# A change to a kernel

A Trainium2 kernel in raw Bass. Each change is traced through the code before it is run; then its result is given, and at the end why.

## The inputs

From the reference program:

~~~python
D_MODEL = 1024
BATCH = 1
SEQ = 512
DEPTH = 2
N_MIXERS = 2
PLE_DIM = 256
ATT_HEADS = 16
ATT_HEAD_DIM = 64
ATT_WIDTH = ATT_HEADS * ATT_HEAD_DIM
QUERY_BLOCK = 128
REC_HEADS = 8
REC_KEY_DIM = 128
REC_VAL_DIM = 128
REC_WIDTH = REC_HEADS * REC_KEY_DIM
REC_VWIDTH = REC_HEADS * REC_VAL_DIM
CHUNK = 64
N_ATT_LAYERS = (DEPTH + 1) // 2
N_REC_LAYERS = DEPTH // 2
EPS = 1e-6
DEPTH_2 = 1
HEAD_DIM = 64
N_HEADS_A = 8
N_HEADS_B = 8
WIDTH_A = N_HEADS_A * HEAD_DIM
WIDTH_B = N_HEADS_B * HEAD_DIM
ROPE_DIM = HEAD_DIM // 4
ROPE_THETA = 500000.0
IDX_HEADS = 8
IDX_DIM = 64
TOPK_MAX = 256
BLOCK_Q = 128
D_FF = 4 * D_MODEL
IN_SPLITS = (WIDTH_A, WIDTH_A, WIDTH_A,
             WIDTH_B, WIDTH_B, WIDTH_B,
             IDX_HEADS * IDX_DIM, IDX_DIM,
             IDX_HEADS,
             D_MODEL, D_MODEL)
IN_COLS = sum(IN_SPLITS)
_drawn_inputs = setup_inputs
def setup_inputs(seed=0):
    out = dict(first_inputs(seed))
    for name, value in second_inputs(seed + 1).items():
        if name != "x":
            out[name + "_2"] = value
    return out
def setup_inputs(seed=0):
    import zlib
    import numpy as np
    out = dict(_drawn_inputs(seed))
    spreads = {}
    factors = {'b_ada_2': 4.807, 'g_post_mix_2': 3.677, 'g_pre_ffn_2': 3.712, 'g_post_ffn_2': 3.82}
    for name, (base, spread) in spreads.items():
        noise = np.random.default_rng([zlib.crc32(name.encode()), seed]).standard_normal(out[name].shape)
        drawn = base * np.exp(spread * noise) if base else spread * noise
        out[name] = __import__('jax').numpy.asarray(drawn.astype(out[name].dtype))
    for name, factor in factors.items():
        out[name] = (out[name] * factor).astype(out[name].dtype)
    return out
~~~

## The kernel

This version passes the check below. Parts that the changes do not touch are left out, as marked.

~~~python
from contextlib import ExitStack
import numpy as np
import concourse.bass as bass
from concourse import mybir
P = 128
T = 512
TT = T // P
D = 1024
KT = D // P
G = 512
HD = 64
NEG = -3.0e38
# ... lines 13 to 21 left out
GATE_A = [3, 7, 0, 4, 1, 5, 2, 6]
GATE_B = [3, 7, 0, 4, 1, 5, 2, 6]
TREE = {4: 0, 8: 128, 16: 192, 32: 224, 64: 240, 128: 248}
KOFF = [0, 128, 384, 768]
REC_UNITS = [(0, 1), (2, 3), (4, 5), (6, 7), (8,), (9, 10), (11, 12), (13,)]
# ... lines 27 to 33 stand in the diff
I32 = mybir.dt.int32
ALU = mybir.AluOpType
ACT = mybir.ActivationFunctionType
AX = mybir.AxisListType
TV = "DDDDAADDADDAA"
# ... lines 39 to 44 left out
STAGES = [
    ("tv0", "AAAA", 2, 0, 0), ("v0", "AAAA", 2, 0, 0), ("fl0", "A", 0, 0, 0), ("q0", "A" * 8, 4, 0, 0), ("ka0", "AAAA", 2, 0, 0),
    ("kb0", "AAAAA", 2, 0, 0), ("ada_c", "A", 0, 0, 0), ("g0", "", 4, 0, 0),
# ... lines 48 to 70 left out
PRODUCTS = [("B11", "A11", 1), ("T1", "S1", 5), ("B22", "S4", 3), ("T3", "S3", 7), ("B21", "A12", 2), ("T2", "S2", 6), ("T4", "A22", 4)]
LAST_OF_K0, LAST_OF_K1 = 2 * 3 + 1, 2 * 4 + 1
def tiles_done(step):
    return (STK_AHEAD + sum(a + b for a, b in STK_DENSE[:step + 1])) // KT
def gate_bank(l, m):
# ... lines 76 to 81 stand in the diff
    def __init__(self, eng, sem):
        self.eng, self.sem, self.n = eng, sem, 0
    def mark(self, ins):
        self.n += 1
# ... lines 86 to 88 left out
    def after(self, ins):
        self.mark(ins)
        self.wait()
def build(nc, a):
    ctx = ExitStack()
    with ctx:
# ... lines 95 to 101 left out
        at = {x: slots_at + 4 * 4096 * j for j, x in enumerate("ABCD")}
        slot = {x: slots[:, 4096 * j:4096 * j + 4096] for j, x in enumerate("ABCD")}
        feat = {x: slot[x][:, :].rearrange("p (k t) -> p k t", k=KT) for x in "ABCD"}
        tok = {x: slot[x][:, :].rearrange("p (t d) -> p t d", t=TT) for x in "ABCD"}
# ... lines 106 to 125 left out
        grow = sb("gain_row", [P, D])
        mask_at = nc.sbuf_base
        mask = sb("causal_mask", [P, T])
        ident = sb("ident", [P, P])
# ... lines 130 to 159 left out
        tok_p = slot["C"][:, 0:1024].rearrange("p (t d) -> p t d", t=TT)
        junk = [slot["C"][:, 2048 + D * j:3072 + D * j] for j in range(2)]
        mod_rows = slot["C"][0:48, 1024:1152]
# ... lines 163 to 169 left out
        strict_neg = grow[:, 0:P]
        t_at = {1: at["C"], 2: at["C"] + 8192, 3: at["D"], 4: at["D"] + 8192}
# ... lines 172 to 186 left out
        def product_sum(j, m):
            if j in (2, 3):
                return tok["B"][:, m, (j - 2) * G:(j - 1) * G]
            if j in (4, 5):
                return tok["B"][:, 2 + m, (j - 4) * G:(j - 3) * G]
            return feat["A"][:, {1: 0, 6: 2, 7: 4}[j] + m, :]
        stk_att = [slot["A"][:, 1024 * (r + 1):1024 * (r + 2)].rearrange("p (e c) -> p e c", e=2) for r in range(3)]
        stk_home = [tok["C"][:, 2 * r:2 * r + 2, 0:G] for r in range(2)]
# ... lines 195 to 203 left out
        r_tree = wl[:, 0:4, :].rearrange("p a (b c) -> p (a b) c", b=2)
        r_kt = [wl[:, 4 + e, 0:384] for e in range(2)]
        r_st = [[wl[:, 4 + e, 384:512]] + [wl[:, 6, (2 * e + j) * P:(2 * e + j + 1) * P] for j in range(2)] for e in range(2)]
        r_junk = wl[:, 7, 0:2 * P]
# ... lines 208 to 214 stand in the diff
        ps = ctx.enter_context(nc.psum_tensor("banks", [P, 8, 512], F32))
        w_landed = [sem(f"w_landed{s}") for s in range(SLOTS)]
        w_split, w_ready, w_free = sem("w_split"), sem("w_ready"), sem("w_free")
        bank_full, free = sem("bank_full"), {"A": sem("free_act"), "D": sem("free_dve")}
# ... lines 219 to 222 left out
        S = {}
        def sg(name):
            if name not in S:
                S[name] = sem(name)
            return S[name]
# ... lines 228 to 265 left out
        for name, count in (("v0", 1), ("q0", 2), ("ka0", 1)):
# ... lines 267 to 269 left out
        by_tiles("g0")
# ... lines 271 to 305 left out
        def _(sp):
# ... lines 307 to 332 left out
            first = [2 * D, 2 * D + G, 0, G, D, D + G]
            for k in range(2):
                sp.dma_start(x_cols[:, k, :], a["c_x_cols"][k * P:k * P + P, :]).then_inc(sg(f"first_in{k}"), 16)
                s = slot_of() if k == 0 else 0
                sp.dma_start(raw[0][:, k, :], win0[k * P:k * P + P, first[0]:first[0] + G]).then_inc(sg(f"first_in{k}"), 16)
# ... lines 338 to 403 left out
        def _(pool):
# ... lines 405 to 463 left out
        def _(pe):
# ... lines 465 to 523 left out
            def groups(name, count, kinds, skip=0, **kw):
                n0, c0 = BASE[name][0] + 4 * skip, BASE[name][1] + 2 * skip
                for g in range(count):
                    group(n0 + 4 * g, c0 + 2 * g, kinds, **kw)
            def turn(n, t, src, ready):
                pe.wait_ge(*ready)
                for b in range(2):
                    wait_bank(n + b)
                    for k in range(4):
                        f = (4 * b + k) * P
                        tr = pe.transpose(bank(n + b)[:, k * P:k * P + P], src[:, t, f:f + P], ident[:, :])
                    tr.then_inc(bank_full, 1)
            def first_turns(name, ready):
                for t in range(2):
                    turn(BASE[name][0] + TV_T[t], t, tok["D"], (ready, t + 1))
            def norm_and_values(name, ready):
                n0, c, _, _ = BASE[name]
                def part(m, ch, k0=0, kn=4):
# ... lines 542 to 546 left out
                for ch in range(2):
                    for m in range(2):
# ... lines 549 to 553 left out
                        if (ch, m) == (1, 1):
                            part(1, 1, 0, 1)
                            turn(n0 + TV_T[2], 2, tok["D"], (ready, 3))
                            part(1, 1, 1, 3).then_inc(bank_full, 1)
                        elif ch == 1:
                            part(m, ch).then_inc(bank_full, 1)
                        else:
                            part(m, ch)
                turn(n0 + TV_T[3], 3, tok["D"], (ready, 4))
                for m in range(2, 4):
                    pe.wait_ge(*emptied(n0 + TV_T[m] + 1))
                    wait_bank(n0 + TV_V[m])
                    mm = part(m, 0)
                    if m == 3:
                        mm.then_inc(w_free, 1)
                    part(m, 1).then_inc(bank_full, 1)
            def beside(x, tile, k):
                c = BASE[x][1] + tile // 2
                cut = slice(tile % 2 * P, tile % 2 * P + P)
                if k == 0:
                    pe.wait_ge(sg(x + "_free"), tile + 1)
                    pe.wait_ge(w_ready, c - 1)
                w_h, w_l = beside_h[c % SLOTS][:, k, cut], beside_l[c % SLOTS][:, k, cut]
                pe.matmul(ps[:, 7, :], w_h, xh[:, k, :], start=k == 0, stop=False)
                pe.matmul(ps[:, 7, :], w_h, xl[:, k, :], start=False, stop=False)
                mm = pe.matmul(ps[:, 7, :], w_l, xh[:, k, :], start=False, stop=k == 7)
                if k == 7:
                    mm.then_inc(sg(x + "_full"), 1)
# ... lines 582 to 584 left out
            def attention_scores(x, bias, q_of, k_of, t):
                i, r = divmod(t, 3)
                if t >= 2:
                    pe.wait_ge(sg(x + "_max"), rows_of_steps(t - 2))
                for q, c in ATT_ROWS[r]:
                    kw = (q + 1) * P
                    banks = [ps[:, 2 * (t % 2) + e, c:c + kw] for e in range(2)]
                    for e in range(2):
                        hs = slice(HD * e, HD * e + HD)
                        mm = pe.matmul(banks[e], q_of(i)[hs, q * P:q * P + P], k_of(i)[hs, 0:kw], start=True, stop=not bias)
                        if not bias and (q, c) == ATT_ROWS[r][-1]:
                            mm.then_inc(sg(x + "_scores"), 1)
                    if bias:
                        for e in range(2):
                            hs = slice(HD * e, HD * e + HD)
                            mm = pe.matmul(banks[e], sel_neg[hs, 2 * i + e:2 * i + e + 1].broadcast_to([HD, P]), bias_k[hs, 0:kw],
# ... lines 601 to 607 stand in the diff
                def turns(t):
                    pe.wait_ge(sg(x + "_norm"), rows_of_steps(t))
                    for e in range(2):
                        for c in range(0, ATT_COLS[t % 3], P):
                            mm = pe.transpose(ps[:, 4 + e, c:c + P], probs[e][t % 3][:, c:c + P], ident[:, :])
                    mm.then_inc(sg(x + "_turned"), 1)
                def sums(t):
                    i, r = divmod(t, 3)
                    if r == 0 and i >= 1:
                        pe.wait_ge(sg(x + "_out"), i)
                    pe.wait_ge(sg(x + "_evac"), t + 1)
                    for q, c in ATT_ROWS[r]:
                        for j in range(q + 1):
                            for e in range(2):
                                mm = pe.matmul(ps[HD * e:HD * e + HD, 6, q * P:q * P + P], v_of(j, 2 * i + e),
                                               turned[:, e, c + j * P:c + j * P + P], start=j == 0, stop=j == q)
                    if r == 2:
                        mm.then_inc(sg(x + "_summed"), 1)
                def units(n):
# ... lines 627 to 635 stand in the diff
                    if t + 2 < steps:
                        scores(t + 2)
                    turns(t)
                    if ahead and t == steps - 1:
                        ahead()
                    units(dense[t + 1])
                sums(steps - 1)
# ... lines 643 to 661 left out
            def row_of_roots(ch, m):
                if ch == 0 and m == 0:
                    pe.wait_ge(const_in, 16)
                    pe.wait_ge(*emptied(n0))
                    for t in range(TT):
                        mm = pe.matmul(ps[:, 0, t * P:t * P + P], stat[:, 32 + t:33 + t].broadcast_to([P, P]), ident[:, :], start=True, stop=True)
                    mm.then_inc(sg("row_full"), 1)
            groups("v0", 1, False, between=row_of_roots)
# ... lines 670 to 695 left out
            picks = ident[:, :].rearrange("p (q r) -> p r q", q=4)
            for c in range(4):
                mm = pe.matmul(bank(n)[:, 8 * c:8 * c + 8], ada_rows[:, c * P:c * P + P], picks[:, 0:2, :], start=True, stop=True)
            mm.then_inc(bank_full, 1)
            of_fox = (lambda i: feat["A"][:, i, :]), (lambda i: feat["B"][:, i, :])
            def first_fox_scores():
                all_banks_free("outa0")
# ... lines 703 to 710 stand in the diff
                       between=last_pair_turned if l else None)
                if l == 0:
                    pe.wait_ge(sg("g0_free"), KT + 1)
                n = BASE[f"pt{l}"][0]
                pe.wait_ge(sg("p_in"), 16 * (l + 1))
                for k in range(2):
                    wait_bank(n + k)
                    for t in range(TT):
                        tr = pe.transpose(bank(n + k)[:, t * P:t * P + P], tok_p[:, t, k * P:k * P + P], ident[:, :])
                    tr.then_inc(bank_full, 1)
                if l == 1:
# ... lines 722 to 724 left out
                    pe.transpose(bank(n)[:, 0:P], small[:, 0:P], ident[:, :]).then_inc(bank_full, 1)
                groups(f"outb{l}", 1, False, act_h=yh, act_l=yl)
                n0, c0, _, _ = BASE[f"mid{l}"]
# ... lines 728 to 733 left out
                group_by_halves(BASE[f"pg{l}"][0] + 4, BASE[f"pg{l}"][1] + 2, xh, xl, last=gate_bank(l, 7),
                                ahead_of_last=lambda: first_turns(f"tv{l + 1}", sg(f"tv{l + 1}_xn")))
            def turn_output(i, e, b):
                pe.wait_ge(sg("rec_out"), 2 * i + (e + 1))
                for j in range(TT):
                    mm = pe.transpose(ps[:, b, j * P:j * P + P], tok["D"][:, j, (2 * i + e) * P:(2 * i + e + 1) * P], ident[:, :])
# ... lines 740 to 766 left out
            for i in range(4):
                q_, k_ = [feat["A"][:, 2 * i + e, :] for e in range(2)], [feat["C"][:, 2 * i + e, :] for e in range(2)]
                if i < 2:
                    pe.wait_ge(sg("f_ready"), 2 if i == 0 else KT)
                for s in range(8):
# ... lines 772 to 774 left out
                    for e in range(2):
# ... lines 776 to 782 left out
                        for j in range(TT):
                            for b in range(0, P, w if s < 6 else 2 * w):
                                ks, qs = j * P + b, j * P + b + (w if s > 5 else 0)
                                mm = pe.matmul(ps[b:b + w, e, j * w:j * w + w], k_[e][:, ks:ks + w], q_[e][:, qs:qs + w],
# ... lines 787 to 803 left out
                for e in range(2):
                    v0 = (2 * i + e) * P
# ... lines 806 to 810 left out
                for e in range(2):
                    v0 = (2 * i + e) * P
# ... lines 813 to 829 left out
            n, c, _, _ = BASE["qi2"]
# ... lines 831 to 849 left out
            n, c, _, _ = BASE["vb2"]
            for m in range(TT):
# ... lines 852 to 862 left out
                for q in range(1, TT):
                    kw = (q + 1) * P
# ... lines 865 to 904 left out
            def stick_output(t):
# ... lines 906 to 909 left out
                for q, c in STK_ROWS[r]:
                    for j in range(q + 1):
                        for e in range(2):
                            v0 = G + i * P + HD * e
# ... lines 914 to 917 left out
            dense = [0]
# ... lines 919 to 937 left out
            n0, c0, _, _ = BASE["merge2"]
# ... lines 939 to 948 left out
            n0, c, _, _ = BASE["norm3"]
# ... lines 950 to 974 left out
            n, c, _, _ = BASE["ffn"]
# ... lines 976 to 1008 left out
        def _(act):
            A = Chain(act, act_self)
            highs = [0]
            def high(c):
# ... lines 1013 to 1017 left out
                act.activation(wh[s][:, 0:kn, :], raw[s][:, 0:kn, :], ACT.Copy).then_inc(w_split, 1)
            def high_after(name, d=0):
                high(BASE[name][1] + d + 2)
            def empty(n, dst, func=ACT.Copy, **kw):
                act.wait_ge(bank_full, n + 1)
                act.activation(dst, ps[:, n % 8, :], func, **kw).then_inc(free["A"], 1)
# ... lines 1024 to 1027 left out
            def square(name, src, total, to=None):
# ... lines 1029 to 1032 left out
                act.activation(to, src, ACT.Square, scale=1.0 / 32.0, accum_out=total).then_inc(sg(name + "_squared"), 1)
                squares.append((sg(name + "_squared"), 1 + sum(x[0] is sg(name + "_squared") for x in squares)))
            def add_eps(name, x):
                act.wait_ge(*squares[-1])
                act.activation(x, x, ACT.Identity, bias=eps).then_inc(sg(name + "_eps"), 1)
            def root(name, dst, x, bias):
                act.wait_ge(*squares[-1])
                act.activation(dst, x, ACT.Sqrt, bias=bias).then_inc(sg(name + "_root"), 1)
# ... lines 1041 to 1043 left out
            def turned(name, n, t):
                for b in range(2):
                    act.wait_ge(bank_full, n + b + 1)
                    act.activation(xh[:, 4 * b:4 * b + 4, t * P:t * P + P], ps[:, (n + b) % 8, :].rearrange("p (k c) -> p k c", k=4),
                                   ACT.Copy).then_inc(sg(name + "_hi"), 1)
# ... lines 1049 to 1069 left out
            def out_and_ple(l):
                if l == 0:
                    act.wait_ge(sg("fox_out"), 8)
                act.dma_start(tok_p, a["p"][l, 0].rearrange("(t p) d -> p t d", p=P)).then_inc(sg("p_in"), 16)
                if l == 1:
                    act.wait_ge(sg("post0"), TT)
                    act.dma_start(grow[:, :], a["norm_post"][1].partition_broadcast(P)).then_inc(sg("gain_row_in"), 16)
# ... lines 1077 to 1083 left out
                for k in range(2):
                    act.wait_ge(bank_full, n + k + 1)
                    act.activation(p_h[:, k, :], ps[:, (n + k) % 8, :], ACT.Copy).then_inc(sg(f"pt{l}_hi"), 1)
                if l == 1:
                    n = BASE["modt"][0]
                    act.wait_ge(bank_full, n + 1)
                    act.activation(mod_rows, ps[0:48, n % 8, 0:P], ACT.Copy).then_inc(free["A"], 1)
# ... lines 1091 to 1107 left out
                if l == 0:
                    act.dma_start(g_row, a["norm_pre"][1].partition_broadcast(P)).then_inc(sg("rows_in"), 16)
                else:
                    act.wait_ge(sg("mod_out"), 16)
                    act.dma_start(g_row, mods.ap()[1].partition_broadcast(P)).then_inc(sg("rows_in"), 16)
                    act.dma_start(s_row, mods.ap()[0].partition_broadcast(P)).then_inc(sg("rows_in"), 16)
                    act.dma_start(wki, a["c_w_ki"].rearrange("p (k n) -> p k n", k=KT)).then_inc(const_in, 16)
                n0, _, u0, _ = BASE[f"pg{l}"]
                name = f"tv{l + 1}"
                def gate(m):
                    empty_to_ev(gate_bank(l, m), u0 + m, ACT.Sigmoid)
                def square_of_half(m):
                    half, t = divmod(m, 4)
# ... lines 1121 to 1123 left out
                high_after(f"pg{l}", 0)
                for m in range(8):
                    if m == 4:
                        high_after(f"pg{l}", 2)
                    if m == 7:
                        turned(name, BASE[name][0] + TV_T[0], 0)
                        turned(name, BASE[name][0] + TV_T[1], 1)
                        high_after(f"pg{l}", 3)
                    gate(m)
                    if m == 1:
                        high_after(f"pg{l}", 1)
# ... lines 1135 to 1143 left out
                norm_and_values(name, (lambda m: tok["D"][:, m, 0:G]) if l == 0 else (lambda m: tok["C"][:, m, 0:G]))
            def beside(x, tile, dst):
                act.wait_ge(sg(x + "_full"), tile + 1)
                act.activation(dst, ps[:, 7, :], ACT.Copy).then_inc(sg(x + "_free"), 1)
            def attention(x, pairs, side, dense, probs, turned, emptied, first_tile_early=False, ahead_of_last=None):
                steps = 3 * pairs
                def exps(t):
                    for e in range(2):
                        for q, c in ATT_ROWS[t % 3]:
                            x_, k = probs[e][t % 3][:, c:c + (q + 1) * P], 2 * q + e
                            exped[0] += 1
                            act.wait_ge(sg(x + "_max"), exped[0])
                            act.activation(x_, x_, ACT.Exp, scale=-1.0, bias=nmax[:, k:k + 1], accum_out=esum[:, k:k + 1])\
                               .then_inc(sg(x + "_exp"), 1)
                def gate_tiles(last):
                    for tile in range(moved[0], last):
                        if ahead_of_last and tile == KT - 1:
                            ahead_of_last()
                        emptied(tile)
                        if tile % 2:
                            high_after(side, tile // 2)
                    moved[0] = max(moved[0], last)
                exped, moved = [0], [0]
                exps(0)
                exps(1)
                for t in range(steps):
                    if t > 0:
                        gate_tiles(tiles_behind(dense, t - 1))
                    act.wait_ge(sg(x + "_turned"), t + 1)
                    w = ATT_COLS[t % 3]
                    act.activation(turned[:, :, 0:w], ps[:, 4:6, 0:w], ACT.Copy).then_inc(sg(x + "_evac"), 1)
                    if t == 0 and first_tile_early:
                        gate_tiles(tiles_behind(dense, 0))
                    if t + 2 < steps:
                        exps(t + 2)
                gate_tiles(KT)
                act.wait_ge(sg(side + "_free"), KT + 1)
            def gate_of_fox(tile):
                g, th = feat["A"][:, tile, :], feat["B"][:, tile, :]
                act.wait_ge(sg("g0_full"), tile + 1)
                act.activation(g, ps[:, 7, :], ACT.Copy, scale=0.5).then_inc(sg("g0_free"), 1)
                act.wait_ge(sg("g0_free"), tile + 2)
                act.activation(th, g, ACT.Tanh).then_inc(sg("g0_tanh"), 1)
# ... lines 1187 to 1189 left out
            for k in range(KT):
                act.wait_ge(sg(f"first_in{k if k < 2 else k // 2 + 1}"), 32 if k % 4 < 2 else 16)
                act.activation(xh[:, k, :], x_cols[:, k, :], ACT.Copy, scale=gain0[:, k:k + 1]).then_inc(sg("first_hi"), 1)
                if k % 4 == 2:
                    act.wait_ge(w_landed[k // 4], 16)
                act.activation(wh[k // 4][:, k % 4, :], raw[k // 4][:, k % 4, :], ACT.Copy).then_inc(sg("first_hi"), 1)
            highs[0] = 2
            act.dma_start(ident[:, :], a["c_ident"]).then_inc(const_in, 16)
            A.after(act.activation(stat[:, 40:48], c_col, ACT.Silu))
# ... lines 1199 to 1205 stand in the diff
            for m in range(TT):
                square("tv0", h[:, m, :], stat[:, 8 + m:9 + m], to=tok["A"][:, m, :])
                root("tv0", stat[:, 32 + m:33 + m], stat[:, 8 + m:9 + m], eps)
            high(3)
            act.wait_ge(sg("tv0_inv"), TT)
            for m in range(TT):
                empty(BASE["tv0"][0] + m, tok["C"][:, m, 0:G], scale=stat[:, 32 + m:33 + m])
            high_after("v0", 0)
            for m in range(TT):
                empty(BASE["v0"][0] + m, tok["C"][:, m, G:D], scale=stat[:, 32 + m:33 + m])
            high_after("v0", 1)
            n = BASE["fl0"][0]
            act.wait_ge(sg("fl_split"), 1)
            empty(n, feat["B"][:, 6, :], ACT.Identity, bias=bfc)
# ... lines 1220 to 1222 left out
            A.after(act.activation(feat["B"][:, 7, :], feat["B"][:, 7, :], ACT.Exp, scale=-1.0))
            act.activation(feat["B"][:, 7, :], feat["B"][:, 7, :], ACT.Ln, bias=1.0).then_inc(sg("fl_ln"), 1)
            act.preload_act_table_set("exp_and_others")
            empty_groups("q0", 2, lambda m: feat["A"][:, m, :], scale=HD ** -0.5)
            act.wait_ge(sg("fox_bias"), 1)
            empty_groups("ka0", 1, lambda m: feat["B"][:, m, :])
            high_after("kb0", 0)
            for m in range(4):
                empty(kb0_bank(m), feat["B"][:, 4 + m, :])
                if m == 1:
                    empty(ADA_ROWS, ada_rows)
                    act.sem_inc(sg("g0_free"), 1)
            n = BASE["ada_c"][0]
            act.wait_ge(bank_full, n + 1)
# ... lines 1237 to 1243 stand in the diff
            empty_groups("v1", 1, lambda m: tok["D"][:, m, G:D])
            n0, _, u0, _ = BASE["fq1"]
            for m in range(8):
                if m % 4 == 0:
                    high_after("fq1", m // 2)
                empty_to_ev(n0 + m, u0 + m, ACT.Sigmoid)
                if m % 4 == 3:
                    high_after("fq1", m // 2)
# ... lines 1252 to 1255 left out
            act.activation(ada_rows, ps[:, BASE["ada_l"][0] % 8, :], ACT.Copy).then_inc(sg("rows_moved"), 1)
# ... lines 1257 to 1260 left out
            def far(i, e, s):
                w = 1 << s - 1
                act.wait_ge(sg("lev_used"), 16 * i + (2 * s + e + 1))
                for b in range(0, P, 2 * w):
                    ins = act.activation(chunked(r_sc[e], slice(b, b + w), b + w, w), chunked(ps[:, e, 0:TT * w], slice(b, b + w), 0, w), ACT.Copy)
                ins.then_inc(sg("far_kept"), 1)
            act.wait_ge(sg("r_cleared"), 1)
            for i in range(4):
                beside("g1", 2 * i, gate1(2 * i))
                for e in range(2):
                    act.wait_ge(sg("lev_kept"), 12 * i + (e + 11))
                    for b in range(0, P, 32):
                        ins = act.activation(chunked(r_sc[e], slice(b, b + 32), b, 32), chunked(r_near[e], slice(b, b + 32), 0, 32), ACT.Copy)
# ... lines 1274 to 1277 left out
                for e in range(2):
                    act.wait_ge(sg("kd_turned"), 2 * i + (e + 1))
                    act.activation(r_kt[e], ps[:, 3 + e, 0:384], ACT.Copy).then_inc(sg("kd_copied"), 1)
                beside("g1", 2 * i + 1, gate1(2 * i + 1))
                high_after("g1", i)
                for e in range(2):
                    act.wait_ge(sg("rec_full"), 2 * i + (e + 3))
                    for j in range(TT):
                        act.activation(r_junk[:, (4 * e + j) % 2 * P:(4 * e + j) % 2 * P + P], ps[:, 3 + e, j * P:j * P + P],
                                       ACT.Square, accum_out=stat2[:, i * 8 + 4 * e + j:i * 8 + 4 * e + j + 1])\
# ... lines 1288 to 1290 left out
                act.activation(r, r, ACT.Sqrt, bias=eps, scale=1.0 / P).then_inc(sg("o_root"), 1)
# ... lines 1292 to 1295 left out
                for e in range(2):
                    for j in range(TT):
                        ins = act.activation(tok["D"][:, j, (2 * i + e) * P:(2 * i + e + 1) * P], ps[:, 3 + e, j * P:j * P + P],
                                             ACT.Copy, scale=stat2[:, i * 8 + 4 * e + j:i * 8 + 4 * e + j + 1])
# ... lines 1300 to 1304 left out
            def rope_out(g):
                for hh in range(2):
                    act.dma_start(rows_of_heads(straight, g, hh, 0, 16), feat["B"][HD * hh:HD * hh + 16, 4 * g:4 * g + 4, :])\
                       .then_inc(sg("rope_out"), 16)
                    for f in (0, 8):
                        act.dma_start(rows_of_heads(swapped, g, hh, f, 8), feat["B"][HD * hh + 8 - f:HD * hh + 16 - f, 4 * g:4 * g + 4, :])\
                           .then_inc(sg("rope_out"), 16)
            def rope_rows_back(g):
                act.wait_ge(sg("rope_out"), 96 * (g + 1))
                for j, x in enumerate((straight, swapped)):
# ... lines 1315 to 1318 left out
            def roped_back(g):
                act.wait_ge(sg("roped_out"), 16 * (g + 1))
                for hh in range(2):
                    act.dma_start(feat["B"][HD * hh:HD * hh + 16, 4 * g:4 * g + 4, :], rows_of_heads(turned_by_rope, g, hh, 0, 16))\
# ... lines 1323 to 1333 left out
            n, _, u, _ = BASE["qi2"]
# ... lines 1335 to 1342 left out
            for m in range(TT):
# ... lines 1344 to 1346 left out
                for j in range(6):
# ... lines 1348 to 1351 left out
                    kw = (j // 2 + 2) * P
                    act.activation(idx_r[b % 4][:, 0:kw], ps[:, (n + 7 * m + j + 1) % 8, 0:kw], ACT.Relu).then_inc(free["A"], 1)
# ... lines 1354 to 1403 left out
            for t in range(STK_STEPS):
# ... lines 1405 to 1412 left out
                act.activation(stk_turned[:, :, 0:w], ps[:, 4:6, 0:w], ACT.Copy).then_inc(sg("stk_moved"), 1)
# ... lines 1414 to 1423 left out
            n0, _, u0, _ = BASE["merge2"]
# ... lines 1425 to 1436 left out
            act.dma_start(grow[:, :], mods.ap()[2].partition_broadcast(P)).then_inc(sg("gain_row_in"), 16)
            act.dma_start(g_row3, mods.ap()[4].partition_broadcast(P)).then_inc(sg("rows_in"), 16)
            act.dma_start(s_row3, mods.ap()[3].partition_broadcast(P)).then_inc(sg("rows_in"), 16)
# ... lines 1440 to 1451 left out
            def high_by_tiles(k0):
# ... lines 1453 to 1456 left out
                for k in (k0, k0 + 1):
                    act.activation(wh[s][:, k, :], raw[s][:, k, :], ACT.Copy).then_inc(sg("n3_hi"), 1)
# ... lines 1459 to 1478 left out
            act.dma_start(grow[:, :], mods.ap()[5].partition_broadcast(P)).then_inc(sg("gain_row_in"), 16)
            n, c, u, _ = BASE["norm3"]
# ... lines 1481 to 1484 left out
            n, c, u, _ = BASE["ffn"]
            def high_of_t(j, made):
                act.wait_ge(sg("t_made"), made)
                act.activation(t_high[j][:, :, :], t_raw[j][:, :, :], ACT.Copy).then_inc(w_split, 1)
            def high_of_first_columns(c):
# ... lines 1490 to 1493 left out
                act.activation(by_k_h[s][:, :, 0, :], by_k_r[s][:, :, 0, :], ACT.Copy).then_inc(w_split, 1)
            def high_of_y(i):
                act.wait_ge(sg("sums_made"), i + 1)
                left, right, sums = y_parts(0)
                act.activation(sums, y_parts(2)[2], ACT.Copy).then_inc(sg("y_hi"), 1)
                act.activation(right, ev[:, 2:4, :], ACT.Copy).then_inc(sg("y_hi"), 1)
                act.activation(left, ev[:, 0:2, 0:2 * P], ACT.Copy).then_inc(sg("y_hi"), 1)
            for i in range(1, 9):
                if i < 8:
# ... lines 1503 to 1512 left out
                    if i == 7:
                        for m in range(4):
                            act.wait_ge(sg("last_squared"), m + 1)
                            act.activation(xh[:, m, :], ev[:, m, :], ACT.Copy).then_inc(sg("last_hi"), 1)
# ... lines 1517 to 1530 left out
        def _(dve):
# ... lines 1532 to 1561 left out
                V.mark(dve.tensor_tensor(tok["D"][:, t, cut], h[:, t, cut], g[:, cut], ALU.mult))
# ... lines 1563 to 1570 left out
            def first_half(l):
                n = BASE[f"outa{l}"][0]
                dve.wait_ge(sg("gain_row_in"), 16 * (l + 1))
                for m in range(TT):
                    dve.wait_ge(sg(f"outa{l}_squared"), m + 1)
                    dve.tensor_tensor(tok["B"][:, m, 0:G], ps[:, (n + m) % 8, :], grow[:, 0:G], ALU.mult).then_inc(free["D"], 1)
            def gain_of_second_half(l, m):
# ... lines 1578 to 1582 left out
                dve.reciprocal(stat[:, 12 + m:13 + m], stat[:, 12 + m:13 + m]).then_inc(free["D"], 1)
# ... lines 1584 to 1590 left out
            def out_and_ple(l):
# ... lines 1592 to 1595 left out
                    dve.tensor_tensor(p_l[:, k, :], ps[:, (n + k) % 8, :], p_h[:, k, :].bitcast(F32), ALU.subtract).then_inc(free["D"], 1)
# ... lines 1597 to 1600 left out
                n0, _, u0, _ = BASE[f"pg{l}"]
# ... lines 1602 to 1651 left out
            def attention(x, pairs, strip, probs, output, ahead, gate=None, split=None):
                steps = 3 * pairs
                def maxima(t):
                    for e in range(2):
                        dve.wait_ge(sg(x + "_scores"), 2 * t + (e + 1))
                        for q, c in ATT_ROWS[t % 3]:
                            kw, k = (q + 1) * P, 2 * q + e
                            dve.tensor_tensor_reduce(probs[e][t % 3][:, c:c + kw], ps[:, 2 * (t % 2) + e, c:c + kw], strip(q), -1.0,
                                                     -NEG, ALU.add, ALU.min, nmax[:, k:k + 1]).then_inc(sg(x + "_max"), 1)
                def normalised(t):
                    ks = [2 * q + e for q, _ in ATT_ROWS[t % 3] for e in range(2)]
                    a, b = min(ks), max(ks) + 1
                    dve.wait_ge(sg(x + "_exp"), rows_of_steps(t))
                    V.after(dve.reciprocal(rsum[:, a:b], esum[:, a:b]))
                    for q, c in ATT_ROWS[t % 3]:
                        for e in range(2):
                            x_, k = probs[e][t % 3][:, c:c + (q + 1) * P], 2 * q + e
                            dve.tensor_scalar(x_, x_, rsum[:, k:k + 1], None, ALU.mult).then_inc(sg(x + "_norm"), 1)
                maxima(0)
                ahead(0)
                normalised(0)
                maxima(1)
                ahead(1)
                normalised(1)
                ahead(2)
                for t in range(steps):
                    if t + 2 < steps:
                        maxima(t + 2)
                    done = t // 3 - 1 if t % 3 == 0 and t > 0 else None
                    if done is not None:
                        if gate:
                            gate(done)
                        output(done)
                    if 0 < t < steps - 1:
                        normalised(t + 1)
                    if split and done is not None:
                        split(done)
                if gate:
                    gate(pairs - 1)
                ahead(3)
                output(pairs - 1)
                if split:
                    split(pairs - 1)
            def gated_output_of_fox(i):
                g, w = feat["A"][:, i, :], feat["B"][:, i, :]
                dve.wait_ge(sg("fox_summed"), i + 1)
                V.after(dve.tensor_tensor(w, ps[:, 6, :], g, ALU.mult))
                dve.sem_inc(sg("fox_out"), 1)
            def gate_of_fox(i):
                g, w = feat["A"][:, i, :], feat["B"][:, i, :]
                dve.wait_ge(sg("g0_tanh"), i + 1)
                V.after(dve.scalar_tensor_tensor(out=g, in0=w, scalar=1.0, in1=g, op0=ALU.add, op1=ALU.mult))
            def split_of_fox(i):
                w = feat["B"][:, i, :]
                V.after(dve.tensor_copy(yh[:, i, :], w))
                dve.tensor_tensor(yl[:, i, :], w, yh[:, i, :].bitcast(F32), ALU.subtract).then_inc(sg("fox_split"), 1)
# ... lines 1708 to 1711 left out
            def modulation(first, last):
                for n in range(first, last):
# ... lines 1714 to 1727 left out
            def modulation_columns(first, last, sums):
                V.after(dve.tensor_tensor(modc[:, first:last], modc[:, first:last], sums, ALU.add))
# ... lines 1730 to 1755 left out
            for m in range(TT):
                dve.wait_ge(sg("tv0_root"), m + 1)
                dve.reciprocal(stat[:, 32 + m:33 + m], stat[:, 32 + m:33 + m]).then_inc(sg("tv0_inv"), 1)
# ... lines 1759 to 1772 left out
            for m in range(TT):
                x, x_h, x_l = (y[:, 4:8, m * P:m * P + P] for y in (x_cols, xh, xl))
                dve.wait_ge(bank_full, BASE["v0"][0] + m + 1)
                V.after(dve.tensor_copy(x_h, x))
                dve.tensor_tensor(x_l, x, x_h.bitcast(F32), ALU.subtract).then_inc(sg("x_lo"), 1)
            dve.wait_ge(sg("x_lo"), 16)
            V.after(dve.tensor_copy(lbc[:, 0:2, :], lb_in))
            V.after(dve.tensor_tensor(lbc[:, 2, :], lbc[:, 0, :], lbc[:, 1, :], ALU.max))
            dve.tensor_tensor(lbc[:, 3, :], lbc[:, 0, :], lbc[:, 2, :], ALU.subtract)
# ... lines 1782 to 1789 stand in the diff
            V.after(dve.reciprocal(lbc[:, 1, :], lbc[:, 0, :]))
            V.after(dve.tensor_tensor(lbc[:, 3, :], lbc[:, 3, :], lbc[:, 1, :], ALU.mult))
            V.after(dve.tensor_tensor(lbc[:, 4, :], lbc[:, 4, :], lbc[:, 1, :], ALU.mult))
            V.after(dve.tensor_tensor(lbc[:, 1, :], lbc[:, 3, :], lbc[:, 4, :], ALU.add))
            V.after(dve.tensor_tensor(lbc[:, 1, :], lbc[:, 1, :], lbc[:, 3, :], ALU.subtract))
# ... lines 1795 to 1799 left out
            n0, _, u0, _ = BASE["fq1"]
            for m in range(8):
# ... lines 1802 to 1804 left out
                V.after(dve.tensor_scalar(feat["C"][:, m, :], e, lbc[:, 5, m:m + 1], lbc[:, 0, m:m + 1], ALU.mult, ALU.add))
# ... lines 1806 to 1819 left out
            dve.sem_inc(free["D"], 1)
# ... lines 1821 to 1823 left out
            def invert(i):
                dve.wait_ge(sg("o_root"), i + 1)
                dve.reciprocal(stat2[:, 8 * i:8 * i + 8], stat2[:, 8 * i:8 * i + 8]).then_inc(sg("o_inverse"), 1)
# ... lines 1827 to 1836 left out
            for i in range(4):
                q_, k_ = [feat["A"][:, 2 * i + e, :] for e in range(2)], [feat["C"][:, 2 * i + e, :] for e in range(2)]
# ... lines 1839 to 1899 left out
            n, _, u, _ = BASE["qi2"]
            ki_sin, turned = feat["A"][:, 4, :], ps[:, (n + 9) % 8, :].rearrange("p (t c) -> p t c", t=TT)
# ... lines 1902 to 1905 left out
            dve.sem_inc(free["D"], 3)
            V.after(dve.tensor_tensor(ki_raw, ki_raw, ki_sin, ALU.add))
            dve.sem_inc(sg("roped"), 1)
            def index_sums(m):
                for j in range(6):
                    b, q, hh = 6 * m + j, j // 2 + 1, 2 * m + j % 2
                    kw = (q + 1) * P
# ... lines 1913 to 1925 left out
            def choose(q, first=0, last=TOPK // 8):
                kw = (q + 1) * P
# ... lines 1928 to 1999 left out
                        dve.tensor_copy(feat["D"][:, 3 + 4 * j, :], ev[:, j, :]).then_inc(sg("gb2_moved"), 1)
            stick_split(3)
            n0, _, u0, s0 = BASE["merge2"]
# ... lines 2003 to 2011 left out
                        V.after(dve.tensor_tensor(e, e, feat["D"][:, GATE_B[k], :], ALU.mult))
# ... lines 2013 to 2064 left out
            n, c, u, _ = BASE["ffn"]
# ... lines 2066 to 2100 left out
                        dve.sem_inc(free["D"], 1)
# ... lines 2102 to 2117 left out
                dve.tensor_tensor(y, y, ps[:, (n + m) % 8, :], ALU.add).then_inc(free["D"], 1)
            dve.wait_ge(sg("gain_row_in"), 64)
            for t in range(TT):
                dve.wait_ge(*emptied(n + t))
                V.after(dve.tensor_tensor(tok["D"][:, t, 0:G], tok["B"][:, t, 0:G], grow[:, 0:G], ALU.mult))
# ... lines 2123 to 2126 left out
                dve.tensor_tensor(y, y, ps[:, (n + m) % 8, :], ALU.add).then_inc(free["D"], 1)
                dve.wait_ge(*emptied(n + m))
                V.mark(dve.tensor_tensor(tok["D"][:, t, G:D], y, grow[:, G:D], ALU.mult))
            def last_rows(t, c0, c1):
                dve.scalar_tensor_tensor(out=h[:, t, c0:c1], in0=tok["D"][:, t, c0:c1], scalar=stat[:, 12 + t:13 + t], in1=h[:, t, c0:c1],
                                         op0=ALU.mult, op1=ALU.add).then_inc(sg("final"), 1)
# ... lines 2133 to 2204 left out
~~~

## The check

Each version is built for the chip and then run in the instruction-level simulator with its race detector on. The run must end, and the outputs must be finite and agree with the reference within bounds. A version can fail by a data race, a semaphore race, a deadlock, NaN or inf, wrong values, a read of memory that it has not written, or a refusal by the build. The simulator fills memory that was never written with NaN and refuses most reads of bytes that still belong to an earlier tile.

## Change 1, to the kernel above

~~~diff
--- before.py
+++ after.py
@@ -27,7 +27,9 @@
 ATT_ROWS = [[(1, 0), (0, 256)], [(2, 0)], [(3, 0)]]
 ATT_COLS = [384, 384, 512]
 ATT_COUNT = [4, 6, 8]
-FOX_DENSE = [5, 3] + 5 * [3, 2, 3] + 8 * [2]
+FOX_AHEAD = 5
+FOX_DENSE = [(2, 1), (2, 2), (2, 2), (5, 3), (5, 3), (2, 2), (2, 2), (5, 3)] + 4 * [(2, 2)]
+FOX_TWOS = len(FOX_DENSE)
 TOP_DENSE = [5, 3] + 3 * [4, 4, 8] + [4, 4]
 F32 = mybir.dt.float32
 F32R = mybir.dt.float32r
@@ -76,6 +78,12 @@
     return BASE[f"tv{l + 1}"][0] + TV_G if m == 7 else BASE[f"pg{l}"][0] + m
 def rows_of_steps(t):
     return 8 * (t // 3) + ATT_COUNT[t % 3]
+def fox_tiles_done(d):
+    return (FOX_AHEAD + sum(a + b for a, b in FOX_DENSE[:d])) // KT
+def fox_summed_at(d):
+    return [] if d == 0 else list(range(*((2 * d - 3, 2 * d), (2 * d - 2, 2 * d), (2 * d - 2, 2 * d - 1))[d % 3]))
+def fox_pairs_done(d):
+    return [t // 3 for t in fox_summed_at(d) if t % 3 == 2]
 def tiles_behind(dense, t):
     return sum(dense[:t + 2]) // KT
 class Chain:
@@ -208,7 +216,7 @@
         r_near = [wl[:, 7, (2 + e) * P:(3 + e) * P] for e in range(2)]
         bias_k = nc.alloc_sbuf_tensor_at("bias_k", [P, T], F32R, offset=at["D"] + 2048 * 4)
         fox_s = [[ev[:, e, :], ev[:, 2 + e, :], feat["D"][:, 5 + e, :]] for e in range(2)]
-        fox_p = feat["D"][:, 0:2, :]
+        fox_p = [feat["D"][:, 0:2, :], feat["D"][:, 2:4, :], grow[:, :].rearrange("p (e t) -> p e t", e=2)]
         top_s = [[ev[:, e, :], ev[:, 2 + e, :], wl[:, 4 + e, :]] for e in range(2)]
         top_p = wk[:, 4:6, :]
         nmax, esum, rsum = stat[:, 16:24], stat[:, 48:56], stat[:, 56:64]
@@ -601,7 +609,7 @@
                                            start=False, stop=True)
                             if (q, c) == ATT_ROWS[r][-1]:
                                 mm.then_inc(sg(x + "_scores"), 1)
-            def attention(x, pairs, bias, side, dense, probs, turned, q_of, k_of, v_of, begin, ahead=None, first_units=0):
+            def attention(x, pairs, bias, side, dense, probs, turned, q_of, k_of, v_of, begin, ahead=None):
                 steps, unit = 3 * pairs, [0]
                 def scores(t):
                     attention_scores(x, bias, q_of, k_of, t)
@@ -627,9 +635,8 @@
                     for _ in range(n):
                         beside(side, *divmod(unit[0], KT))
                         unit[0] += 1
-                units(first_units)
                 begin()
-                units(dense[0] - first_units)
+                units(dense[0])
                 for t in range(steps):
                     if t > 0:
                         sums(t - 1)
@@ -703,8 +710,47 @@
                 pe.wait_ge(sg("fox_bias"), 1)
                 attention_scores("fox", True, *of_fox, 0)
                 attention_scores("fox", True, *of_fox, 1)
-            attention("fox", 8, True, "g0", FOX_DENSE, fox_s, fox_p, *of_fox,
-                      lambda j, hd: tok["C"][:, j, HD * hd:HD * hd + HD], begin=first_fox_scores, first_units=1)
+            def fox_turns(t):
+                pe.wait_ge(sg("fox_norm"), rows_of_steps(t))
+                if t > 0:
+                    pe.wait_ge(sg("fox_evac"), t)
+                for e in range(2):
+                    for c in range(0, ATT_COLS[t % 3], P):
+                        mm = pe.transpose(ps[:, 4 + e, c:c + P], fox_s[e][t % 3][:, c:c + P], ident[:, :])
+                mm.then_inc(sg("fox_turned"), 1)
+            def fox_sums(t):
+                i, r = divmod(t, 3)
+                if r == 0 and i >= 1:
+                    pe.wait_ge(sg("fox_out"), i)
+                pe.wait_ge(sg("fox_evac"), t + 1)
+                for q, c in ATT_ROWS[r]:
+                    for j in range(q + 1):
+                        for e in range(2):
+                            v0 = HD * (2 * i + e)
+                            mm = pe.matmul(ps[HD * e:HD * e + HD, 6, q * P:q * P + P], tok["C"][:, j, v0:v0 + HD],
+                                           fox_p[t % 3][:, e, c + j * P:c + j * P + P], start=j == 0, stop=j == q)
+                if r == 2:
+                    mm.then_inc(sg("fox_summed"), 1)
+            fox_unit = [0]
+            def fox_beside(units):
+                for _ in range(units):
+                    beside("g0", *divmod(fox_unit[0], KT))
+                    fox_unit[0] += 1
+            fox_beside(1)
+            first_fox_scores()
+            fox_beside(FOX_AHEAD - 1)
+            for d, (between_turns, after_turns) in enumerate(FOX_DENSE):
+                for t in fox_summed_at(d):
+                    fox_sums(t)
+                if d + 1 < FOX_TWOS:
+                    attention_scores("fox", True, *of_fox, 2 * d + 2)
+                    attention_scores("fox", True, *of_fox, 2 * d + 3)
+                fox_turns(2 * d)
+                fox_beside(between_turns)
+                fox_turns(2 * d + 1)
+                fox_beside(after_turns)
+            for t in fox_summed_at(FOX_TWOS):
+                fox_sums(t)
             def out_and_ple(l):
                 groups(f"outa{l}", 1, False, act_h=yh, act_l=yl, ready=(sg("rec_split" if l else "fox_split"), 0),
                        tile_ready=None if l else lambda m: (sg("fox_out"), 8 if m == 3 else 7),
@@ -1199,7 +1245,6 @@
             act.sem_inc(sg("c_silu"), 1)
             act.dma_start(wfl, a["c_w_fl"].rearrange("p (k n) -> p k n", k=KT)).then_inc(sg("fl_in"), 16)
             act.dma_start(mask[:, :], a["c_mask"]).then_inc(late_in, 16)
-            act.dma_start(grow[:, :], a["norm_post"][0].partition_broadcast(P)).then_inc(sg("gain_row_in"), 16)
             act.preload_act_table_set("sqrt_and_others")
             high(2)
             act.wait_ge(sg("x_in"), 16)
@@ -1237,7 +1282,37 @@
             act.activation(msum.rearrange("p (i c) -> p c i", c=4), ps[:, n % 8, 0:32].rearrange("p (c i) -> p c i", c=4), ACT.Copy)\
                .then_inc(free["A"], 1)
             high_after("kb0", 1)
-            attention("fox", 8, "g0", FOX_DENSE, fox_s, fox_p, gate_of_fox)
+            def fox_exps(t):
+                for e in range(2):
+                    for j, (q, c) in enumerate(ATT_ROWS[t % 3]):
+                        x, k = fox_s[e][t % 3][:, c:c + (q + 1) * P], 2 * q + e
+                        act.wait_ge(sg("fox_max"), rows_of_steps(t) - (2 - e) * len(ATT_ROWS[t % 3]) + j + 1)
+                        act.activation(x, x, ACT.Exp, scale=-1.0, bias=nmax[:, k:k + 1], accum_out=esum[:, k:k + 1])\
+                           .then_inc(sg("fox_exp"), 1)
+            def fox_evacuated(t):
+                w = ATT_COLS[t % 3]
+                act.wait_ge(sg("fox_turned"), t + 1)
+                act.activation(fox_p[t % 3][:, :, 0:w], ps[:, 4:6, 0:w], ACT.Copy).then_inc(sg("fox_evac"), 1)
+            def gates_of_fox(first, last):
+                for tile in range(first, last):
+                    gate_of_fox(tile)
+                    if tile % 2:
+                        high_after("g0", tile // 2)
+            fox_exps(0)
+            fox_exps(1)
+            for d in range(FOX_TWOS):
+                if d > 0:
+                    gates_of_fox(fox_tiles_done(d - 1), fox_tiles_done(d))
+                if d + 1 < FOX_TWOS:
+                    fox_exps(2 * d + 2)
+                fox_evacuated(2 * d)
+                if d + 1 < FOX_TWOS:
+                    fox_exps(2 * d + 3)
+                fox_evacuated(2 * d + 1)
+            gates_of_fox(fox_tiles_done(FOX_TWOS - 1), KT)
+            act.wait_ge(sg("g0_free"), KT + 1)
+            act.wait_ge(sg("fox_summed"), 8)
+            act.dma_start(grow[:, :], a["norm_post"][0].partition_broadcast(P)).then_inc(sg("gain_row_in"), 16)
             act.wait_ge(sg("lb_sub"), 1)
             act.activation(lbc[:, 3:5, :], lbc[:, 3:5, :], ACT.Exp).then_inc(sg("lb_exp"), 1)
             out_and_ple(0)
@@ -1782,8 +1857,43 @@
             dve.tensor_tensor(lbc[:, 4, :], lbc[:, 1, :], lbc[:, 2, :], ALU.subtract).then_inc(sg("lb_sub"), 1)
             modulation(0, 8)
             dve.wait_ge(late_in, 16)
-            attention("fox", 8, lambda q: mask[:, 384 - q * P:512], fox_s, gated_output_of_fox, lambda part: None,
-                      gate=gate_of_fox, split=split_of_fox)
+            def fox_maxima(t):
+                for e in range(2):
+                    dve.wait_ge(sg("fox_scores"), 2 * t + (e + 1))
+                    for q, c in ATT_ROWS[t % 3]:
+                        kw, k = (q + 1) * P, 2 * q + e
+                        dve.tensor_tensor_reduce(fox_s[e][t % 3][:, c:c + kw], ps[:, 2 * (t % 2) + e, c:c + kw], mask[:, 384 - q * P:512], -1.0,
+                                                 -NEG, ALU.add, ALU.min, nmax[:, k:k + 1]).then_inc(sg("fox_max"), 1)
+            def fox_normalised(t):
+                ks = [2 * q + e for q, _ in ATT_ROWS[t % 3] for e in range(2)]
+                a, b = min(ks), max(ks) + 1
+                dve.wait_ge(sg("fox_exp"), rows_of_steps(t))
+                V.after(dve.reciprocal(rsum[:, a:b], esum[:, a:b]))
+                for q, c in ATT_ROWS[t % 3]:
+                    for e in range(2):
+                        x, k = fox_s[e][t % 3][:, c:c + (q + 1) * P], 2 * q + e
+                        dve.tensor_scalar(x, x, rsum[:, k:k + 1], None, ALU.mult).then_inc(sg("fox_norm"), 1)
+            fox_maxima(0)
+            fox_maxima(1)
+            fox_normalised(0)
+            fox_normalised(1)
+            for d in range(FOX_TWOS):
+                if d + 1 < FOX_TWOS:
+                    fox_maxima(2 * d + 2)
+                for i in fox_pairs_done(d):
+                    gate_of_fox(i)
+                    gated_output_of_fox(i)
+                if d + 1 < FOX_TWOS:
+                    dve.wait_ge(sg("fox_turned"), 2 * d + 1)
+                    fox_maxima(2 * d + 3)
+                    fox_normalised(2 * d + 2)
+                    fox_normalised(2 * d + 3)
+                for i in fox_pairs_done(d):
+                    split_of_fox(i)
+            for i in fox_pairs_done(FOX_TWOS):
+                gate_of_fox(i)
+                gated_output_of_fox(i)
+                split_of_fox(i)
             out_and_ple(0)
             dve.wait_ge(sg("lb_exp"), 1)
             V.after(dve.tensor_tensor(lbc[:, 0, :], lbc[:, 3, :], lbc[:, 4, :], ALU.add))
~~~

### Trace

1. The hunks in order.
- Constants: FOX_DENSE becomes 12 pairs; FOX_AHEAD and FOX_TWOS are new.
- Helpers: `fox_tiles_done`, `fox_summed_at`, `fox_pairs_done`.
- `fox_p` becomes three buffers: feat D 0:2, feat D 2:4 and `grow`.
- The shared PE `attention` loses `first_units`.
- PE gets a fox loop over two steps at a time (banks 0-3 scores, 4-5 turned, 6 sums, 7 gate tiles).
- ACT drops the early `grow` DMA, gets its own fox loop, then issues that DMA after `fox_summed` 8.
- DVE gets its own fox loop.

2. Counts. The pairs of FOX_DENSE add to 3+4+4+8+8+4+4+8+16 = 59, and with 5 ahead 64 = 8 tiles of 8 units. FOX_TWOS is 12, so the steps are 0..23. `fox_summed_at` gives d=1: 0,1; d=2: 2; d=3: 3,4,5; d=4: 6,7; d=5: 8; d=6: 9,10,11; d=12: 21,22,23. Every step occurs once, in order. Pairs finish at d = 2,3,5,6,8,9,11,12. `fox_tiles_done(d)` for d=0..11 is 0,1,1,2,3,4,4,5,6,6,7,7, and the tail does tile 7.

3. Is bank 4-5 overwritten while ACT still reads it? `fox_turns(t)` has `pe.wait_ge(sg("fox_evac"), t)`, so the copy of step t-1 is complete. Score banks 2*(t%2)+e are held by `fox_max` at `rows_of_steps(t - 2)`, kept in `attention_scores`. Bank 6 is held by `fox_out` at i on each r=0.

4. Are the `fox_p` buffers reused too soon? `fox_evacuated(t)` overwrites what `fox_sums(t-3)` read, and ACT waits only for `fox_turned`. PE at trip d has issued sums at least through 2d-2 (d%3==2 is the smallest) before any turn. evac(2d) needs sums(2d-3), evac(2d+1) needs sums(2d-2). The Trainium skill's TensorE page states that MATMULs start and complete in program order, so `fox_turned` covers those reads. At d=2: evac(5) replaces step 2's buffer, and sums(2) precedes turns(4). The margin is exact.

5. Probability slots `fox_s[e][t % 3]`. `fox_maxima(2d+2)` replaces step 2d-1; its `fox_scores` count comes from matmuls issued after turns(2d-1), so in-order completion covers it. `fox_maxima(2d+3)` replaces step 2d, whose turn comes after those scores, and an explicit `dve.wait_ge(sg("fox_turned"), 2 * d + 1)` supplies the order. At d=0 that is step 3 over step 0, wait 1.

6. Statistics. `nmax` columns repeat every three steps; maxima(2d+2) follows normalised(2d-1), which waited for that step's exponentials. `esum` is rewritten by exps(t) only after maxima(t), itself after the waited reciprocal of t-3. The new `fox_max` wait for t=0 gives 1,2,3,4; t=1 gives 5,6; t=3 gives 9..12 with rows 12. These match DVE's e-outer order.

7. Can the three loops lock? Trip d, assuming trip d-1 completes: PE sums need evac 2d, from ACT trip d-1. Scores 2d+2 and 2d+3 need maxima 2d and 2d+1, done earlier. DVE maxima(2d+2) runs, PE turns(2d) has its `fox_norm`, DVE then passes `fox_turned` 2d+1. ACT evac(2d) follows exps(2d+2), then exps(2d+3) needs maxima(2d+3), which needs only the turn. PE turns(2d+1) needs evac(2d). No cycle so far.

8. Gate tiles within that order. Tile 1 starts at unit 8, in PE trip 1, needing `g0_free` 2; ACT does tile 0 at the start of its trip 1, after PE finished unit 7 in trip 0. Tile 2 starts at unit 16 in trip 3; ACT does tile 1 at the start of trip 3. Tile 5 starts at unit 40 in trip 7, ACT tile 4 at trip 7; tile 7 starts at unit 56 in trip 10, ACT tile 6 there. Weight conversions follow each odd tile: tile 4 (trip 5) uses the one after tile 1 in trip 3 or earlier.
DVE pair outputs: pair 0 at d=2 needs tanh 1 (ACT trip 1) and `fox_summed` 1 (PE trip 2); pair 1 at d=3 needs tanh 2 (ACT trip 3); pair 4 at d=8 needs tanh 5 (trip 7). PE sums(3) at trip 3 waits `fox_out` 1, made in DVE trip 2 after maxima(6), whose scores PE issued in trip 2. Pair 7 comes after the loop. No cycle.

9. A sharper question: `gate_of_fox(tile)` on ACT overwrites feat A and feat B of that index, which are q and k of the same pair. Are the pair's last scores (step 3*tile+2) finished? Tile 0 ends with trip 0, step 2 scored in trip 0 before. Tile 1: ends trip 2, step 5 in trip 1. Tile 2: ends trip 3, step 8 in trip 3 before its units. Tile 3: trip 4, step 11 in trip 4. Tile 4: trip 6, step 14 in trip 6. Tile 5: trip 7, step 17 in trip 7. Tile 6: trip 9, step 20 in trip 9. Tile 7: trip 11, step 23 in trip 10. `g0_full` therefore follows those scores on PE every time.

10. `grow` as buffer 2. Steps with t%3==2 write w=512 in both halves, all 1024 columns; sums read c+j*128 up to 512. The other steps write and read 384. The gain row now loads after `act.wait_ge(sg("fox_summed"), 8)`, which follows sums(23), the last reader. `first_half(0)` still waits `gain_row_in` 16, and no other increment of that semaphore is printed before it. The old load came early with no wait printed just before it, so no fox-time use of `grow` other than the gains is visible. Dtype: `fox_s` in `ev` and feat D is transposed against `ident`, another `sb` tensor of default dtype like `grow`; nothing printed shows a mismatch with tok C.

11. feat D 2:4 is elements 1024..2047. `bias_k` sits at 2048 (feat D 4) and `fox_s` at 5 and 6, so no overlap. Other users of D 2:4 before the output projection stand in left-out lines; none printed is live there.

12. Tail. PE's `outa0` waits remain on `fox_out` 7 and 8 and `fox_split`; bank 7 is covered by `g0_free` KT+1 before the pt stage. DVE waits `lb_exp` only after `out_and_ple(0)`, and ACT reaches `lb_sub` without needing DVE's output of pair 7. The other caller of `attention` and any other use of FOX_DENSE are left out, so they are not judged.

13. No printed line yields a fault. The riskiest new access is ACT's copy into `fox_p[t % 3]` guarded only by `fox_turned`, closed because `fox_sums` through 2d-2 is issued before `fox_turns(2 * d)`. Next is the gate overwriting q and k, closed by FOX_DENSE's placement. The remaining risk is hidden users of feat D 2:4. The forecast is a pass.

Verdict before the run: it passes the check (chance of passing: 83 in 100).

### Result

The version passed the check. It also gave the right result on a Trainium2 chip.

## Why change 1 passed

A near version failed with a data race:

~~~text
PsumBankConflict: PSUM bank conflict (core 0): Activation READ(banks) and the earlier PE WRITE(banks) both use PSUM bank 4, partitions 0-31, and nothing orders them: the earlier instruction is PE instruction #670 and engine Activation is only synchronized with PE instructions through #661.
Prior Instruction I-1781 :  PE Matmult out=[dt.float32@banks_set+2304:[[4096, 128], [1, 128]]] in=[dt.float32@ident_set:[[128, 128], [1, 128]], dt.float32@ev_set+1280:[[2048, 128], [1, 128]]] start_tensor_calc=True stop_tensor_calc=True is_transpose=True tile_size=(128, 128) tile_position=(0, 0) 
[cut]
~~~

From that version to this one:

~~~diff
--- before.py
+++ after.py
@@ -713,4 +713,6 @@
             def fox_turns(t):
                 pe.wait_ge(sg("fox_norm"), rows_of_steps(t))
+                if t > 0:
+                    pe.wait_ge(sg("fox_evac"), t)
                 for e in range(2):
                     for c in range(0, ATT_COLS[t % 3], P):
~~~

The shared `attention` issued `sums(t - 1)` before `turns(t)`. Its `pe.wait_ge(sg(x + "_evac"), t + 1)` therefore made PE wait until ACT had copied step t-1 out of banks 4 and 5. The new loop issues `fox_turns(2 * d + 1)` before `fox_sums(2 * d)`, so that cover is gone for odd steps. It is also missing for even steps where `d % 3 == 2`. `fox_turns` supplies the order with `pe.wait_ge(sg("fox_evac"), t)`.

The near version lacks exactly those two lines. Its message pairs ACT's read of bank 4 with a PE transpose into it. Offset 2304 is bank 4, column 256, and `ev_set+1280` is `fox_s[0][1]`, column 256, so the transpose belongs to a step with t % 3 == 1. The numbers fit step 1: #661 as the last transpose of step 0, then 6 matmuls of two `beside` units, then the third transpose, #670. The step is likely, since the message does not name it.

The deciding rule is the PSUM page's: two engines on one bank and quadrant must be kept apart, and hardware does not arbitrate. The near version on a chip: not run.

The trace in hindsight. Step 3 decided it: it quotes the `fox_evac` wait and states that the copy of step t-1 is complete, which is what the near version lacked. Step 13 ranks the `fox_p` copy as riskiest and passes over this bank reuse. Steps 10, 11 and 12 rested partly on left-out lines: earlier users of `grow`, its dtype, other users of feat D 2:4, and the other caller of `attention`. The simulator pass settles those doubts for the checked run, and the correct chip result agrees.

To carry over. When a loop is regrouped so that a PE write to a PSUM bank moves ahead of the instruction whose wait used to cover the bank's reader, check that the write has its own wait on that reader.
